# A change to a kernel

A Trainium2 kernel in raw Bass. Each change is traced through the code before it is run; then its result is given, and at the end why.

## The inputs

From the reference program:

~~~python
D_MODEL = 1024
BATCH = 1
SEQ = 256
DEPTH = 2
D_MIX = D_MODEL
HEAD_DIM = 64
A_HEADS = 6
A_DIM = A_HEADS * HEAD_DIM
IDX_HEADS = 4
IDX_DIM = 64
TOPK_MAX = 256
Q_BLOCK = 128
B_HEADS = 6
B_DK = 64
B_DV = 64
B_DIM = B_HEADS * B_DV
HGRN_CHUNK = 64
C_GROUPS = 4
C_DIM = D_MIX - A_DIM - B_DIM
C_GROUP_DIM = C_DIM // C_GROUPS
C_CHUNK = 128
ROPE_THETA = 10000.0
F_DENSE = 2816
N_EXPERTS = 8
TOP_K = 2
F_EXPERT = 3584
N_DENSE = (DEPTH + 1) // 2
N_MOE = DEPTH // 2
EPS = 1e-6
IN_WIDTHS = (A_DIM, HEAD_DIM, HEAD_DIM, IDX_HEADS * IDX_DIM, IDX_DIM, IDX_HEADS, B_HEADS * B_DK, B_HEADS * B_DK, B_HEADS * B_DV, B_HEADS * B_DV, 2 * C_DIM)
IN_DIM = sum(IN_WIDTHS)
NSA_HEADS = 6
NSA_KV_GROUPS = 2
NSA_REP = NSA_HEADS // NSA_KV_GROUPS
N_BRANCH = 3
CMP_LEN = 32
CMP_STRIDE = 16
CMP_HIDDEN = 2 * HEAD_DIM
SEL_BLOCK = 64
SEL_TOP_N = 16
WINDOW = 512
NSA_Q_BLOCK = 32
MLA_HEADS = 5
MLA_Q_RANK = 256
MLA_KV_RANK = 128
MLA_NOPE_DIM = 64
MLA_ROPE_DIM = 32
MLA_V_DIM = 64
def setup_inputs(seed=0):
    out = dict(first_inputs(seed))
    for name, value in second_inputs(seed + 1).items():
        if name != "x":
            out[name + "_2"] = value
    return out
def setup_inputs(seed=0):
    import zlib
    import numpy as np
    out = dict(_drawn_inputs(seed))
    spreads = {}
    factors = {'hgrn_out_norm': 5.238,
     'gmlp_vnorm_g': 7.005,
     'gmlp_vnorm_b': 5.12,
     'gmlp_b_s': 7.888,
     'ln1_gain_2': 2.981,
     'cmp_pos_k_2': 8.0,
     'cmp_pos_v_2': 11.847,
     'mla_q_norm_2': 8.0,
     'mla_kv_norm_2': 8.0,
     'ret_gn_gain_2': 6.437,
     'ln2_gain_2': 4.414}
    for name, (base, spread) in spreads.items():
        noise = np.random.default_rng([zlib.crc32(name.encode()), seed]).standard_normal(out[name].shape)
        drawn = base * np.exp(spread * noise) if base else spread * noise
        out[name] = __import__('jax').numpy.asarray(drawn.astype(out[name].dtype))
    for name, factor in factors.items():
        out[name] = (out[name] * factor).astype(out[name].dtype)
    return out
~~~

## The kernel

This version passes the check below. Parts that the changes do not touch are left out, as marked.

~~~python
from contextlib import ExitStack
import numpy as np
import concourse.bass as bass
from concourse import mybir
F32 = mybir.dt.float32
I32 = mybir.dt.int32
ALU = mybir.AluOpType
ACT = mybir.ActivationFunctionType
AX = mybir.AxisListType.X
P = 128
S = 256
D = 1024
# ... lines 13 to 19 left out
F_DENSE, F_EXPERT, D_FF, NE = 2816, 3584, 4096, 8
# ... lines 21 to 30 left out
    def add(name, a):
        a = np.asarray(a, np.float32)
        a = a.reshape(a.shape[0], -1)
        if a.shape[0] < P:
            a = np.concatenate([a, np.zeros((P - a.shape[0], a.shape[1]), np.float32)])
        CONST[name] = (sum(x.shape[1] for x in parts), a.shape[1])
        parts.append(a)
# ... lines 38 to 54 left out
    def rates(theta, dim, heads, at, width=P):
# ... lines 56 to 88 left out
    at = [0, 0, 0]
# ... lines 90 to 119 left out
    before = [("ada", 0, i) for i in range(4)]
    experts, after = [], []
# ... lines 122 to 157 left out
PLACE = {item: n for n, item in enumerate(BEFORE)}
# ... lines 159 to 162 left out
        self.known, self.names, self.last = known, {}, {}
    def up(self, engine, *name):
        self.last[engine] = self.last.get(engine, 0) + 1
        if name:
            assert (engine, *name) not in self.names, name
            self.names[(engine, *name)] = self.last[engine]
        return 1
    def at(self, engine, *name):
        if self.known is None:
            return 1
        return self.known[(engine, *name)]
    def now(self, engine):
        return self.last[engine]
def program(nc, given, out, known, stop=None, dumps=None):
    count = Counts(known)
    up, at, now = count.up, count.at, count.now
    with ExitStack() as ctx:
# ... lines 180 to 197 left out
        acc = ctx.enter_context(nc.psum_tensor("acc", [P, 4, 512], F32))
        wrk = ctx.enter_context(nc.psum_tensor("wrk", [P, 4, 512], F32))
# ... lines 200 to 219 left out
        freed_by_pe = sem("freed_by_pe")
        freed_by_dve = sem("freed_by_dve")
        pe_done, act_done = sem("pe_done"), sem("act_done")
        dve_done, pool_done = sem("dve_done"), sem("pool_done")
# ... lines 224 to 275 left out
        def slot_of(item):
            return ring[:, PLACE[item] % SLOTS, :]
# ... lines 278 to 282 left out
        def loads(item):
# ... lines 284 to 302 left out
            if kind in ("sgate", "srise"):
                n, first = P * d_pairs(item[1]), S * item[1]
# ... lines 305 to 384 left out
        def body_sync(sp):
# ... lines 386 to 400 left out
            if stop is None:
# ... lines 402 to 419 left out
                with sp.Fori(1, NE) as e:
                    which = sp.value_load(m_order[0:1, bass.ds(e, 1)], min_val=0, max_val=NE - 1)
# ... lines 422 to 437 left out
        ident, ones, headsum = K("ident"), K("ones"), K("headsum")
        rstd = mixT[:, 0, :]
        def settle(eng, name, s):
            eng.wait_ge(s, now(name))
# ... lines 442 to 530 left out
        def ada_vec_pe(pe, i, bank, bank_read):
# ... lines 532 to 540 left out
            for later in range(2):
                for q in range(4):
                    k = 2 * q + later
                    mm = pe.matmul(acc[32 * q:32 * q + 32, bank, :], weights[:, k, :], w[:, k, :], start=not later, stop=bool(later),
                                   skip_group_check=True)
# ... lines 546 to 551 left out
        def ada_sum_pe(pe, i, place, place_read):
# ... lines 553 to 555 left out
            for j in range(4):
                mm = pe.matmul(place[:, j:j + 1], part_sum[i % 2][:, j * P:(j + 1) * P], ones[:, 0:1], start=True, stop=True,
                               skip_group_check=True)
# ... lines 559 to 598 left out
        def ada_end_dve(dve, l, first, last):
            dve.wait_ge(pe_done, at("pe", "ada", 12 * l + last))
            a, b = 4 * first, 4 * last + 4
            dve.tensor_tensor(mods[:, l, a:b], ada_bank(12 * l + last)[:, a:b], columns("b_ada", 48 * l + a, b - a), ALU.add)\
               .then_inc(dve_done, up("dve", "mods", l, last))
# ... lines 604 to 629 left out
        def keep_busy_pe(pe, n, bank=acc):
# ... lines 631 to 662 left out
        def joint_norm_act(act, x_ready):
# ... lines 664 to 670 left out
            act.activation(first_spread, first_spread, ACT.Sqrt).then_inc(act_done, up("act", "first root"))
# ... lines 672 to 700 left out
        def project_pe(pe, tag, plan, i, bank, bank_read):
# ... lines 702 to 714 left out
            if i + 1 == len(plan) or plan[i + 1][1] != item:
                mm.then_inc(freed_by_pe, 1)
# ... lines 717 to 728 left out
        def project_act(act, tag, plan, i, bank):
            name, item, mode, cols, m, p0, places = plan[i]
            if i + 1 == len(plan) or plan[i + 1][1] != item:
                act.wait_ge(freed_by_pe, freeing(item))
# ... lines 733 to 777 left out
        def outproj_last_pe(pe, tag, item, h, ks):
# ... lines 779 to 785 left out
            mm.then_inc(freed_by_pe, 1)
        def residual_dve(dve, tag, gate_of, waits):
            for m in range(KD):
# ... lines 789 to 793 left out
                ins.then_inc(dve_done, up("dve", "residual", tag, m))
        def out_waits(tag, items):
            return [(freed_by_pe, freeing(items[m // 4])) if m % 4 >= 2 else (pe_done, at("pe", "out", tag, m | 1))
                    for m in range(KD)]
        Z = lambda o, *shape: carve(SCR, o, *shape)
# ... lines 799 to 820 left out
        def att_turn_pe(pe, tag, u, b):
# ... lines 822 to 830 left out
            mm.then_inc(pe_done, up("pe", "turned", tag, u))
# ... lines 832 to 914 left out
        def att_act(act, tag, branches, beside=lambda u: None):
            def exps(u, b):
                act.wait_ge(dve_done, at("dve", "masked", tag, u))
                if u >= 2:
                    act.wait_ge(pe_done, at("pe", "turned", tag, u - 2))
# ... lines 920 to 924 left out
            for u, b in enumerate(branches):
# ... lines 926 to 928 left out
                act.wait_ge(pe_done, at("pe", "turned", tag, u))
# ... lines 930 to 942 left out
        def plan1(l):
            items = [("in1", l, i) for i in range(len(IN1))]
# ... lines 945 to 1034 left out
        def gmlp_turn_pe(pe, l):
# ... lines 1036 to 1041 left out
            mm.then_inc(pe_done, up("pe", "ws turned", l))
        def gmlp_mix_pe(pe, l):
# ... lines 1044 to 1046 left out
            for j in range(2):
# ... lines 1048 to 1052 left out
                for p in range(2):
                    i, p0 = 2 * j + p, HD * p
                    mm = pe.matmul(acc[p0:p0 + HD, j, 0:S].rearrange("p (n t) -> p n t", n=2), ones[0:1, 0:HD],
                                   bs[:, i * P:(i + 1) * P].unsqueeze(1).broadcast_to([1, 2, P]), start=False, stop=True,
                                   skip_group_check=True)
                if j == 0:
                    mm.then_inc(pe_done, up("pe", "mixed", l, j))
                else:
                    mm.then_inc(freed_by_pe, 1)
# ... lines 1062 to 1084 left out
        def gmlp_turned_dve(dve, l):
            g_row, b_row, ws, bs, wsT = gmlp_parts(l)
            dve.wait_ge(pe_done, at("pe", "ws turned", l))
            dve.tensor_tensor(wsT, acc[:, 0, :].rearrange("p (g t) -> p g t", g=4),
                              K("upper").unsqueeze(1).broadcast_to([P, 4, P]), ALU.mult).then_inc(dve_done, up("dve", "wsT", l))
        def gmlp_out_dve(dve, l):
            for j in range(2):
                if j == 0:
                    dve.wait_ge(pe_done, at("pe", "mixed", l, 0))
                else:
                    dve.wait_ge(freed_by_pe, freeing(("gmlp", l)))
# ... lines 1096 to 1118 left out
        def turn_values_pe(pe, l):
# ... lines 1120 to 1123 left out
            mm.then_inc(pe_done, up("pe", "v turned", l))
# ... lines 1125 to 1135 left out
        def turn_keys_pe(pe, l):
# ... lines 1137 to 1141 left out
            mm.then_inc(pe_done, up("pe", "k turned", l))
        def kv_pe(pe, l, a):
# ... lines 1144 to 1150 left out
            for t in range(2):
                for turn in range(2):
                    for h in range(2):
                        r = HD * ((h + turn) % 2)
                        mm = pe.matmul(acc[HD * h:HD * h + HD, 2 + r // HD, S * t:S * t + S], r_kT[r:r + HD, 2 * a + t, HD * h:HD * h + HD],
                                       r_pick[4 * a + 2 * h + t][r:r + HD].rearrange("p b v -> p (b v)"), start=True, stop=True,
                                       skip_group_check=True)
# ... lines 1158 to 1181 left out
        def head_sums_pe(pe, l):
# ... lines 1183 to 1187 left out
            mm.then_inc(pe_done, up("pe", "o sums", l))
# ... lines 1189 to 1197 left out
        def turned_values_act(act, l):
            act.wait_ge(pe_done, at("pe", "v turned", l))
# ... lines 1200 to 1204 left out
        def turned_keys_act(act, l):
            act.wait_ge(pe_done, at("pe", "k turned", l))
# ... lines 1207 to 1288 left out
        def head_norm_dve(dve, l):
# ... lines 1290 to 1292 left out
            dve.wait_ge(pe_done, at("pe", "o sums", l))
# ... lines 1294 to 1315 left out
        PRODUCT = {1: wrk[:, 0, :], 2: wrk[:, 1, :], 5: wrk[:, 2, :], 6: acc[:, 0, :], 7: acc[:, 1, :], 3: acc[:, 2, :], 4: acc[:, 3, :]}
        UP_ORDER, LAST_ORDER = (1, 2, 5, 6, 7, 3, 4), (1, 6, 5, 7, 2, 4, 3)
# ... lines 1318 to 1340 left out
        def d_stationary(n):
            raw = d_blocks(n)
# ... lines 1343 to 1353 left out
        def dense_rise_pe(pe, n):
            stationary = d_stationary(n)
            moving = {1: hT[:, 0:4, 0:P], 2: hT[:, 4:8, 0:P], 3: token_sums[:, 3], 4: hT[:, 4:8, P:S],
# ... lines 1357 to 1372 left out
            mm.then_inc(freed_by_pe, 2)
        DENSE_TILES = DENSE_ACTS.rearrange("p h a s -> p (h a) s")
        DOWN_GROUPS = ffn_groups(F_DENSE)
        def dense_down_pe(pe, g):
            f, n = DOWN_GROUPS[g]
            last = g == len(DOWN_GROUPS) - 1
# ... lines 1379 to 1390 left out
            mm.then_inc(freed_by_pe, 1)
# ... lines 1392 to 1406 left out
        def dense_act(act):
            for n in range(D_RISES):
                w = P * d_pairs(d_unit(n))
                act.wait_ge(d_produced, 6 * n + 1)
                act.activation(d_kept[n % 2][:, 0:w], PRODUCT[1][:, 0:w], ACT.Copy).then_inc(d_first_kept, 1)
# ... lines 1412 to 1417 left out
        def d_weight_sums_dve(dve, n):
            raw = d_blocks(n)
# ... lines 1420 to 1422 left out
            for out_, a, b in ((t1, raw[0, 1], raw[0, 0]), (t3, raw[1, 1], raw[0, 1])):
                dve.tensor_tensor(out_, a, b, ALU.subtract).then_inc(d_first_sums, 1)
            for out_, a, b, wait in ((t2, raw[1, 1], t1, (d_first_sums, 2 * n + 1)), (t4, raw[1, 0], t2, (d_weight_sums, 2 * n + 1))):
                dve.wait_ge(*wait)
                dve.tensor_tensor(out_, a, b, ALU.subtract).then_inc(d_weight_sums, 1)
# ... lines 1428 to 1437 left out
        def d_combine_dve(dve, n):
# ... lines 1439 to 1444 left out
            first, v2, v3, v4 = split(d_kept[n % 2]), split(d_u2), split(d_u3), split(d_u4)
# ... lines 1446 to 1449 left out
            dve.tensor_tensor(z_(0, 0), p2, first, ALU.add).then_inc(d_combined, 1)
# ... lines 1451 to 1453 left out
            dve.tensor_tensor(v2, p6, first, ALU.add).then_inc(d_combined, 1)
            dve.wait_ge(d_combined, 7 * n + 2)
            dve.tensor_tensor(v4, p5, v2, ALU.add).then_inc(d_combined, 1)
            dve.wait_ge(d_produced, 6 * n + 5)
            dve.tensor_tensor(v3, p7, v2, ALU.add).then_inc(d_combined, 1)
            dve.wait_ge(d_combined, 7 * n + 4)
            dve.tensor_tensor(z_(1, 1), p5, v3, ALU.add).then_inc(d_combined, 1)
            dve.wait_ge(d_produced, 6 * n + 6)
            dve.tensor_tensor(z_(1, 0), p3, v4, ALU.add).then_inc(d_combined, 1)
            dve.wait_ge(freed_by_pe, freeing(d_room(n)))
            dve.tensor_tensor(z_(0, 1), p4, v3, ALU.add).then_inc(d_combined, 1)
# ... lines 1465 to 1472 left out
        def dense_dve(dve):
# ... lines 1474 to 1482 left out
            for m in range(KD):
                dve.wait_ge(*down_wait(m))
                dve.scalar_tensor_tensor(xT[:, m, :], accv[:, m, :], mods[:, 0, 40 + m:41 + m], xT[:, m, :], ALU.mult, ALU.add)\
                   .then_inc(dve_done, up("dve", "residual", ("ffn", 0), m))
# ... lines 1487 to 1576 left out
        def block1_pe(pe, l):
# ... lines 1578 to 1609 left out
            items = out_items("out1", l)
# ... lines 1611 to 1717 left out
        THIRTY = HD // 2
# ... lines 1719 to 1725 left out
        M_SIL, M_ACT, M_TURNED = Z(0, 768), Z(768, 768), Z(1536, 2, 768)
        L_SIL, L_ACT, L_TURNED = Z(9786, 512), Z(10298, 512), Z(10810, 2, 512)
# ... lines 1728 to 1753 left out
        def route_pe(pe):
            pe.wait_ge(*landing(("router",)))
            wr = slot_of(("router",))[:, 0:64].rearrange("p (k e) -> p k e", k=KD)
            for k in range(KD):
                pe.wait_ge(act_done, at("act", "h", ("ffn", 1), k))
                if k:
                    for t in range(2):
                        mm = pe.transpose(flat_acc[:, t * D + (k - 1) * P:t * D + k * P], hT[:, k - 1, t * P:(t + 1) * P], ident)
                    if k == 4:
                        mm.then_inc(pe_done, up("pe", "h half turned"))
# ... lines 1764 to 1766 left out
            mm.then_inc(freed_by_pe, 1)
            for t in range(2):
                mm = pe.transpose(flat_acc[:, t * D + 7 * P:t * D + 8 * P], hT[:, 7, t * P:(t + 1) * P], ident)
            mm.then_inc(pe_done, up("pe", "h turned"))
# ... lines 1771 to 1777 left out
        def route_act(act):
            by_token = flat_acc.rearrange("p (t d) -> p t d", t=2)
            act.wait_ge(pe_done, at("pe", "h half turned"))
# ... lines 1781 to 1784 left out
            act.wait_ge(pe_done, at("pe", "h turned"))
            act.activation(m_h[:, :, 512:D], by_token[:, :, 512:D], ACT.Copy).then_inc(act_done, up("act", "h tokens"))
        def route_dve(dve):
            dve.wait_ge(freed_by_pe, freeing(("router",)))
# ... lines 1789 to 1797 left out
                dve.tensor_tensor(m_cmp[2 + t], m_cmp[2 + t], K("before").rearrange("p (a b) -> p a b", a=NE), ALU.mult)\
# ... lines 1799 to 1850 left out
            dve.tensor_tensor(o_same, o_same, K("before").rearrange("p (a b) -> p a b", a=NE), ALU.mult).then_inc(ordered, 1)
# ... lines 1852 to 1884 left out
        def experts_any_pe(pe):
# ... lines 1886 to 1891 left out
            def rise(e, g, width):
# ... lines 1893 to 1895 left out
                for j in range(tiles_of(g)):
                    i = first_tile(g) + j
                    pe.wait_ge(ffn_act, e * UP_TILES + (base + i - 3))
                    for kind, lo in (("egate", 0), ("eup", S)):
# ... lines 1900 to 1906 left out
                        elif j == tiles_of(g) - 1:
                            mm.then_inc(freed_by_pe, len(expert_items(kind, g)))
                pe.wait_ge(ffn_act, e * UP_TILES + (base + first_tile(g) + tiles_of(g)))
                pe.transpose(wrk[:, 0, 0:P], ident, ident).then_inc(freed_by_pe, len(expert_items("eup", g)))
            def fall(e, g, blocks):
# ... lines 1912 to 1919 left out
                for item in expert_items("edown", g):
# ... lines 1921 to 1928 left out
                    mm.then_inc(freed_by_pe, 1)
# ... lines 1930 to 1959 left out
        def experts_any_act(act):
            n = len(EXPERT_GROUPS)
            def expert(e, blocks):
# ... lines 1963 to 1972 left out
                act.wait_ge(freed_by_pe, e * FREED + freeing(last_item("edown", n - 1)))
# ... lines 1974 to 1980 left out
        def experts_any_dve(dve):
# ... lines 1982 to 1986 left out
            def expert(e, blocks):
                width = blocks * P
                for i in range(UP_TILES):
                    g, j = i // 8, i % 8
                    if j == 0 and g >= 2:
                        dve.wait_ge(freed_by_pe, e * FREED + freeing(last_item("edown", g - 2)))
# ... lines 1993 to 2045 left out
        def experts_few_pe(pe):
            def arrive(e, item):
                at_ = PLACE[item]
                mine = (at_ - FIRST_EXPERT) // SLOTS + 1
                pe.wait_ge(landed[at_ % SLOTS], e * (16 * (len(EXPERTS) // SLOTS)) + (at_experts[at_ % SLOTS] + 16 * mine))
# ... lines 2051 to 2058 left out
            def rise(e, g):
                for kind, lo in (("egate", GATE_AT), ("eup", UP_AT)):
                    banks_read(e, g, kind)
                    for item in expert_items(kind, g):
# ... lines 2063 to 2068 left out
                        mm.then_inc(freed_by_pe, 1)
            def rise_light(e, g):
                n2, n4 = half_width(g), quarter_width(g)
                for kind, lo in (("egate", GATE_AT), ("eup", UP_AT)):
                    banks_read(e, g, kind)
                    for item in expert_items(kind, g):
# ... lines 2075 to 2082 left out
                        def quarters():
                            for k, at_ in item_ks(item):
                                for c in range(4):
                                    mm = pe.matmul(flat_wrk[quarter(c), lo + n2:lo + n2 + n4], hT[:, k, LIGHT:MIDDLE],
                                                   w[:, at_, c * n4:(c + 1) * n4], start=(k == 0 and n2 == 512), stop=(k == KD - 1),
                                                   skip_group_check=True)
# ... lines 2089 to 2097 left out
                        mm.then_inc(freed_by_pe, 1)
# ... lines 2099 to 2108 left out
            def fall(e, g):
                pe.wait_ge(light_ready, thin_slice(e, g) + 1)
                for item in expert_items("edown", g):
                    arrive(e, item)
                    w = expert_rows(item)
                    for h in range(2):
                        for j in range(4):
                            at_ = (4 * item[2] + j) * P
                            mm = pe.matmul(acc[:, h, :], H_TURNED[:, g % 2, at_:at_ + P], w[:, j, h * 512:(h + 1) * 512],
                                           start=(g == 0 and item[2] == 0 and j == 0), stop=(g == E_LAST and j == 3), skip_group_check=True)
                    mm.then_inc(freed_by_pe, 1)
            def fall_light(e, g):
                pe.wait_ge(light_ready, thin_slice(e, g) + 1)
                turned = (M_TURNED if middle(e) else L_TURNED)[:, g % 2, :]
                per_half, per_quarter = half_width(g) // P, quarter_width(g) // P
                for item in expert_items("edown", g):
                    arrive(e, item)
                    w = expert_rows(item)
                    def halves():
                        for j in range(4):
                            n = 4 * item[2] + j
                            at_ = (n % per_half) * P + (n // per_half) * HD
# ... lines 2131 to 2134 left out
                    def quarters():
                        for j in range(4):
                            n = 4 * item[2] + j
                            at_ = half_width(g) + (n % per_quarter) * P + (n // per_quarter) * THIRTY
# ... lines 2139 to 2150 left out
                    mm.then_inc(freed_by_pe, 1)
# ... lines 2152 to 2154 left out
            def scatter_half(e, half):
                if thin(e):
                    for i in range(2):
                        for d in range(2):
                            rows, at_ = rows_at(e, d), (2 * half + i) * P
# ... lines 2160 to 2163 left out
                        for d in range(2) if middle(e) else ():
                            rows, at_ = quarter(2 * d + half), 512 + i * P
# ... lines 2166 to 2169 left out
                else:
                    for i in range(4):
                        at_ = (4 * half + i) * P
# ... lines 2173 to 2218 left out
        def experts_few_act(act):
            def tokens(e):
# ... lines 2221 to 2233 left out
            def slices(e):
                for g in range(E_LAST + 1):
# ... lines 2236 to 2239 left out
                    turned, n = held_by(e)[2], thin_width(e, g)
                    act.activation(turned[:, g % 2, 0:n], flat_wrk[:, UP_AT:UP_AT + n], ACT.Copy).then_inc(light_ready, 1)
# ... lines 2242 to 2252 left out
        def experts_few_dve(dve):
# ... lines 2254 to 2268 left out
            def share(e, half):
# ... lines 2270 to 2309 left out
        def experts_pe(pe):
            pe.wait_ge(act_done, at("act", "h tokens"))
# ... lines 2312 to 2322 left out
        def experts_end_dve(dve):
# ... lines 2324 to 2328 left out
            for m in (0, 1, 4, 5, 2, 3, 6, 7):
                dve.wait_ge(last_share, 2 if m % 4 < 2 else 4)
                dve.scalar_tensor_tensor(xT[:, m, :], accv[:, m, :], mods[:, 1, 40 + m:41 + m], xT[:, m, :], ALU.mult, ALU.add)\
                   .then_inc(dve_done, up("dve", "residual", ("ffn", 1), m))
# ... lines 2333 to 2343 left out
        def plan2(l):
            items = [("in2", l, i) for i in range(len(IN2))]
# ... lines 2346 to 2350 left out
            def rows(name, i, c, n, place, func=ACT.Copy):
                return [(f"{name}{t}", items[i], f"t{t}", cols(i, c, n), n, 0, [(place[:, t, 0:n], func, 1.0)]) for t in range(2)]
# ... lines 2353 to 2408 left out
        def cmp_act(act, l):
            act.wait_ge(freed_by_pe, freeing(("cmp", l)))
            act.activation(n_kcT[:, 0:15], wrk[:, 1, 0:15], ACT.Copy).then_inc(act_done, up("act"))
            act.activation(n_vcT[0:15, :], wrk[0:15, 2, 0:P], ACT.Copy).then_inc(act_done, up("act", "compressed", l))
        def cmp_hidden_pe(pe, l):
            w1 = slot_of(("cmp", l)).rearrange("p (a j h) -> p a j h", a=2, j=16)
            pe.wait_ge(*landing(("cmp", l)))
            pe.wait_ge(dve_done, at("dve", "blocks", l))
            for turn in range(4):
                for a in range(2):
                    for q in range(4):
                        j = 4 * turn + q
                        mm = pe.matmul(wrk[32 * q:32 * q + 32, a, 0:P], n_blk[:, a, j, :], w1[:, a, j, :], start=(turn == 0), stop=(turn == 3),
                                       skip_group_check=True)
# ... lines 2423 to 2428 left out
        def cmp_out_pe(pe, l):
            w2 = slot_of(("mla", l))[:, 1600:1728]
            pe.wait_ge(*landing(("mla", l)))
            pe.wait_ge(act_done, at("act", "hidden", l))
            for g_ in range(2):
                mm = pe.matmul(wrk[HD * g_:HD * g_ + HD, 1, 0:15], w2[:, 0:HD], n_hid[:, 0, 15 * g_:15 * g_ + 15], start=True, stop=True)
            for g_ in range(2):
                mm = pe.matmul(wrk[0:15, 2, HD * g_:HD * g_ + HD], n_hid[:, 1, 15 * g_:15 * g_ + 15], w2[:, HD:P], start=True, stop=True)
            mm.then_inc(freed_by_pe, 1)
        def mla_entries(l):
            s = slot_of(("mla", l))
# ... lines 2440 to 2451 left out
        def latent_sums_pe(pe, l, bank, bank_read):
# ... lines 2453 to 2456 left out
            pe.matmul(acc[:, bank, S:2 * S], ones, l_tmp3[:, 2, :], start=True, stop=True).then_inc(pe_done, up("pe", "latent sums", l))
# ... lines 2458 to 2461 left out
        def latent_sums_dve(dve, l, bank):
            dve.wait_ge(pe_done, at("pe", "latent sums", l))
# ... lines 2464 to 2478 left out
        STEPS_FIRST = ("p nq0", "p nq1", "p nq2", "p nkc", "p nvc", "p nks", "r nkc", "p nvs0", "p nvs1", "r nks", "p nkw",
                       "r nq0", "p nvw0", "r nq1", "p nvw1", "r nkw", "p ng0", "r nq2", "p ng1", "p cq0", "p cq1")
        BESIDE = (("p ckv", "p kpe"), ("p rq0", "sums"), ("p rq1", "r kpe"), ("p rq2", "r rq0"), ("p rk0", "r rq1"),
# ... lines 2482 to 2491 left out
        def step_read(l, n):
# ... lines 2493 to 2497 left out
            if kind == "sums":
                return dve_done, at("dve", "latent mean squares", l)
            return dve_done, at("dve", "rope", rope_step(l, name)[0], name)
        def step_pe(pe, l, n):
# ... lines 2502 to 2506 left out
            elif kind == "r":
                tag, i, entry, ready = rope_step(l, name)
                rope_tile_pe(pe, tag, entry, bank, bank_read, ready)
            elif kind == "sums":
                latent_sums_pe(pe, l, bank, bank_read)
            else:
# ... lines 2513 to 2518 left out
                if name == entries[-1][0]:
                    mm.then_inc(freed_by_pe, 1)
                else:
                    mm.then_inc(pe_done, up("pe", "mla", l, name))
        def step_act(act, l, n):
# ... lines 2524 to 2527 left out
            elif kind == "m":
                entries = mla_entries(l)
                _, m, width, parts, place = [entry for entry in entries if entry[0] == name][0]
                if name == entries[-1][0]:
                    act.wait_ge(freed_by_pe, freeing(("mla", l)))
# ... lines 2533 to 2535 left out
        def step_dve(dve, l, n):
# ... lines 2537 to 2540 left out
            elif kind == "sums":
                latent_sums_dve(dve, l, 2 + n % 2)
        def steps_beside(u):
            first = len(STEPS_FIRST) + sum(len(steps) for steps in BESIDE[:u])
            return range(first, first + len(BESIDE[u])) if u < len(BESIDE) else ()
        def branches2(l):
            out = []
            for i, br, g_ in [(i, br, g_) for i in range(3) for br in range(3) for g_ in range(2)]:
# ... lines 2549 to 2557 left out
                out.append(dict(q=q, k=k, v=v, mask=K("cmp_hide") if br == 0 else K("causal"), kind="cmp" if br == 0 else "causal",
                                scale=float(HD) ** -0.5, gate=lambda t, c=3 * h + br: n_gate[:, t, c:c + 1], first=br == 0,
                                last=br == 2, head=2 * i + g_, p0=HD * (h % 2), place=mixT[HD * (h % 2):HD * (h % 2) + HD, h // 2, :],
# ... lines 2561 to 2563 left out
            for h in range(5):
                p0 = HD * (h % 2)
                out.append(dict(q=l_q[0:96, h, :], k=l_k[0:96, h, :], v=lambda t, h=h: l_v[:, t, HD * h:HD * h + HD],
                                mask=K("causal"), kind="causal", scale=96.0 ** -0.5, gate=None, first=True, last=True, p0=p0, head=6 + h,
# ... lines 2568 to 2576 left out
        def ret_pe(pe, l):
# ... lines 2578 to 2592 left out
            def values(heads):
# ... lines 2594 to 2597 left out
                for part in range(2):
                    for h in heads:
                        j, p0 = ret_at(h)
                        v, a = t_v[:, part, HD * h:HD * h + HD], t_a[h % 4]
                        if part == 0:
                            pe.matmul(acc[p0:p0 + HD, j, 0:S], v, a[:, 0:S], start=True, stop=False, skip_group_check=True)
                        else:
                            pe.matmul(acc[p0:p0 + HD, j, P:S], v, a[:, S:384], start=False, stop=True, skip_group_check=True)\
# ... lines 2606 to 2616 left out
            items = out_items("out2", l)
            outproj_first_pe(pe, items[1], 1, (2, 3), ATTENDED2)
            pe.wait_ge(act_done, at("act", "ret o", l))
            head_sums(t_q, "ret means")
            outproj_first_pe(pe, items[0], 0, (0, 1), ATTENDED2)
            pe.wait_ge(act_done, at("act", "ret squares", l))
            head_sums(t_k, "ret variances")
            outproj_first_pe(pe, items[0], 0, (2, 3), ATTENDED2)
            outproj_first_pe(pe, items[1], 1, (0, 1), ATTENDED2)
# ... lines 2626 to 2635 left out
        def ret_dve(dve, l):
            decay = slot_of(("decay", l))[:, 0:5 * 384].rearrange("p (h n) -> p h n", h=5)
# ... lines 2638 to 2650 left out
            for i, (rows, tiles, sums) in enumerate(parts):
                dve.scalar_tensor_tensor(t_q[rows, tiles, :], sums, -1.0 / HD, t_q[rows, tiles, :], ALU.mult, ALU.add)\
                   .then_inc(dve_done, up("dve", "ret centred", l) if i else up("dve"))
            dve.wait_ge(pe_done, at("pe", "ret variances", l))
            for i, (rows, tiles, sums) in enumerate(parts):
                dve.tensor_scalar(t_k[rows, tiles, :], sums, 1.0 / HD, EPS, ALU.mult, ALU.add)\
                   .then_inc(dve_done, up("dve", "ret spreads", l) if i else up("dve"))
            dve.wait_ge(act_done, at("act", "ret roots", l))
            for rows, tiles, sums in parts:
                dve.reciprocal(t_k[rows, tiles, :], t_k[rows, tiles, :]).then_inc(dve_done, up("dve"))
            settle(dve, "dve", dve_done)
            for rows, tiles, sums in parts:
# ... lines 2663 to 2675 left out
            root_act(act, at("dve", "mean square", tag), ("root", tag), late_rstd)
        def late_norm_pe(pe, tag):
            for k in range(KD):
                pe.wait_ge(act_done, at("act", "squares", tag, k))
                mm = pe.matmul(wrk[:, 3, 0:S], ones, late_squares[:, k, :], start=(k == 0), stop=(k == KD - 1))
            mm.then_inc(pe_done, up("pe", "sum of squares", tag))
        def late_norm_dve(dve, tag):
            dve.wait_ge(pe_done, at("pe", "sum of squares", tag))
            dve.tensor_scalar(late_rstd, wrk[:, 3, 0:S], 1.0 / D, EPS, ALU.mult, ALU.add).then_inc(dve_done, up("dve", "mean square", tag))
            inverse_root_dve(dve, ("root", tag), late_rstd)
            settle(dve, "dve", dve_done)
        N_UP = D_FF // 512
        ALL_ACTS = Z(0, 32, S)
        A4 = ALL_ACTS.rearrange("p (h a) s -> p h a s", h=2)
        z_sums = Z(8448, 2, 4, S)
        z_flat = Z(8448, 2, 1024)
# ... lines 2692 to 2697 stand in the diff
            kind, l, i = mlp_item(l, n)
            return kind + "room", l, i
        def up_blocks(l, i):
# ... lines 2701 to 2711 stand in the diff
            return PRODUCT[x][:, 0:S]
        def weights_at(l, n, i):
            return 4 * (2 * N_UP * l + n) + i
        def combined_at(l, i):
            return 7 * (N_UP * l + i)
        def produced_at(l, i, o):
            return 6 * (N_UP * l + i) + o + 1
        def rise_fast_pe(pe, l, i):
            item = ("sup", l, i)
            raw = up_blocks(l, i)
            ts = {n: weight_sum(l, i, n) for n in (1, 2, 3, 4)}
            stationary = {1: raw[0, 0], 2: raw[1, 0], 3: raw[1, 1], 4: ts[4], 5: ts[1], 6: ts[2], 7: ts[3]}
            moving = {1: hT[:, 0:4, 0:P], 2: hT[:, 4:8, 0:P], 3: token_sums[:, 3], 4: hT[:, 4:8, P:S],
                      5: token_sums[:, 0], 6: token_sums[:, 1], 7: token_sums[:, 2]}
            pe.wait_ge(*landing(item))
            for o, x in enumerate(UP_ORDER):
# ... lines 2728 to 2733 left out
                if x == 4:
                    pe.wait_ge(weights_summed, weights_at(l, i, 4))
                if i == 0 and x in (3, 5, 6):
                    pe.wait_ge(tokens_summed, 4 * l + {5: 1, 6: 3, 3: 4}[x])
                for t in range(2):
                    for k in range(4):
                        if i == 0 and t == 0 and x in (1, 2):
                            pe.wait_ge(act_done, at("act", "h", ("mlp", l), k if x == 1 else 4 + k))
                        mm = pe.matmul(up_region(x)[:, t * P:(t + 1) * P], stationary[x][:, k, t * P:(t + 1) * P], moving[x][:, k, :],
                                       start=(k == 0), stop=(k == 3), skip_group_check=True)
                if o < 6:
                    mm.then_inc(produced, 1)
            mm.then_inc(freed_by_pe, 2)
        def fall_fast_pe(pe, l, i):
            raw = down_blocks(l, i)
# ... lines 2749 to 2757 stand in the diff
            for x in LAST_ORDER if last else UP_ORDER:
                if x == 5:
                    pe.wait_ge(weights_summed, weights_at(l, n, 1))
                    pe.wait_ge(acts_summed, 4 * (N_UP * l + i) + 1)
                if x == 6:
                    pe.wait_ge(weights_summed, weights_at(l, n, 3))
                    pe.wait_ge(acts_summed, 4 * (N_UP * l + i) + 3)
                if x == 3:
                    pe.wait_ge(acts_summed, 4 * (N_UP * l + i) + 4)
                if x == 4:
                    pe.wait_ge(weights_summed, weights_at(l, n, 4))
# ... lines 2769 to 2780 stand in the diff
            for i in range(N_UP):
                fall_fast_pe(pe, l, i)
        def fallen_at(l, x):
            return 6 * l + LAST_ORDER.index(x) + 1
        def mlp_act(act, l):
            def square(i):
                act.wait_ge(z_ready, N_UP * l + i + 1)
                act.activation(A4[:, :, 2 * i:2 * i + 2, :], z_sums[:, i % 2].rearrange("p (h t) s -> p h t s", h=2), ACT.Square).then_inc(squared, 1)
            for i in range(N_UP):
                act.wait_ge(produced, produced_at(l, i, 0))
                act.activation(kept[:, i % 2, :], up_region(1), ACT.Copy).then_inc(first_kept, 1)
                if i:
                    square(i - 1)
            square(N_UP - 1)
            act.wait_ge(fallen, fallen_at(l, 1))
            act.activation(kept, PRODUCT[1].rearrange("p (a s) -> p a s", a=2), ACT.Copy).then_inc(first_kept, 1)
        def weight_sums_dve(dve, l, n):
            room = mlp_room(l, n)
            raw = up_blocks(l, n) if n < N_UP else down_blocks(l, n - N_UP)
# ... lines 2800 to 2802 left out
            if n < N_UP:
# ... lines 2804 to 2806 left out
            for out_, a, b, wait in ((t1, raw[0, 1], raw[0, 0], 0), (t3, raw[1, 1], raw[0, 1], 0), (t2, raw[1, 1], t1, 1), (t4, raw[1, 0], t2, 3)):
                if wait:
                    dve.wait_ge(weights_summed, weights_at(l, n, wait))
                for part in parts:
                    ins = dve.tensor_tensor(part(out_), part(a), part(b), ALU.subtract)
                ins.then_inc(weights_summed, 1)
        def token_sums_dve(dve, l):
            s1, s2, s3, s4 = (token_sums[:, i] for i in range(4))
            for k in (3, 7):
                dve.wait_ge(act_done, at("act", "h", ("mlp", l), k))
# ... lines 2817 to 2822 left out
        def act_sums_dve(dve, l, i):
            s1, s2, s3, s4 = (act_sums(i)[:, j] for j in range(4))
            low, high = (A4[:, h, 2 * i:2 * i + 2, :] for h in range(2))
            dve.wait_ge(squared, N_UP * l + (N_UP - 1 + i if i < 2 else i + 1))
            if i >= 2:
                dve.wait_ge(freed_by_pe, freeing(mlp_room(l, N_UP + i - 2)))
            base = 4 * (N_UP * l + i)
            dve.tensor_tensor(s1, low[:, :, P:S], high[:, :, P:S], ALU.add).then_inc(acts_summed, 1)
            dve.tensor_tensor(s3, low[:, :, 0:P], low[:, :, P:S], ALU.subtract).then_inc(acts_summed, 1)
            dve.wait_ge(acts_summed, base + 1)
            dve.tensor_tensor(s2, s1, low[:, :, 0:P], ALU.subtract).then_inc(acts_summed, 1)
            dve.wait_ge(acts_summed, base + 3)
            dve.tensor_tensor(s4, high[:, :, 0:P], s2, ALU.subtract).then_inc(acts_summed, 1)
        def combine_dve(dve, l, i):
# ... lines 2837 to 2840 left out
            p2, p5, p6, p7, p3, p4 = (two(up_region(x)) for x in UP_ORDER[1:])
            own = combined_at(l, i)
            first = two(kept[:, i % 2, :])
            v2, v3, v4 = two(u2), two(u3), two(u4)
            dve.wait_ge(first_kept, (N_UP + 1) * l + i + 1)
            if i >= 2:
                dve.wait_ge(squared, N_UP * l + i - 1)
            dve.wait_ge(produced, produced_at(l, i, 1))
            dve.tensor_tensor(z_(0, 0), p2, first, ALU.add).then_inc(combined, 1)
            dve.wait_ge(produced, produced_at(l, i, 3))
            dve.tensor_tensor(v2, p6, first, ALU.add).then_inc(combined, 1)
            dve.wait_ge(combined, own + 2)
            dve.tensor_tensor(v4, p5, v2, ALU.add).then_inc(combined, 1)
            dve.wait_ge(produced, produced_at(l, i, 4))
            dve.tensor_tensor(v3, p7, v2, ALU.add).then_inc(combined, 1)
            dve.wait_ge(combined, own + 4)
            dve.tensor_tensor(z_(1, 1), p5, v3, ALU.add).then_inc(combined, 1)
            dve.wait_ge(produced, produced_at(l, i, 5))
            dve.tensor_tensor(z_(1, 0), p3, v4, ALU.add).then_inc(combined, 1)
            dve.wait_ge(freed_by_pe, freeing(mlp_room(l, i)))
            dve.tensor_tensor(z_(0, 1), p4, v3, ALU.add).then_inc(combined, 1)
            dve.wait_ge(combined, own + 7)
            z = z_sums[:, i % 2]
            dve.scalar_tensor_tensor(z, z, 0.0, late_rstd.unsqueeze(1).broadcast_to([P, 4, S]), ALU.max, ALU.mult).then_inc(z_ready, 1)
        def mlp_end_dve(dve, l):
# ... lines 2866 to 2901 stand in the diff
                if i == N_UP - 1:
                    act_sums_dve(dve, l, 0)
                combine_dve(dve, l, i)
            for i in range(N_UP - 1):
                weight_sums_dve(dve, l, N_UP + 1 + i)
                act_sums_dve(dve, l, i + 1)
            mlp_end_dve(dve, l)
        def vec_cols(name, l):
            return lambda k: column(name, 8 * l + k)
        LATENTS_AT, SHARED_KEY_AT = 0, 11
        assert STEPS[-1] == "m mv1" and "p rg2" in STEPS[:steps_beside(SHARED_KEY_AT)[0]]
        def block2_pe(pe, l):
            tag = ("2", l)
            if l:
                norm_pe(pe, ("ln1", l))
            else:
# ... lines 2918 to 2933 left out
            late_norm_pe(pe, ("mlp", l))
            mlp_pe(pe, l)
        def block2_act(act, l):
            tag = ("2", l)
            if l:
                gained_norm_act(act, ("ln1", l), residual_of(("mlp", 0)))
# ... lines 2940 to 2961 left out
            late_norm_act(act, ("mlp", l), residual_of(("out2", l)), vec_cols("ln2_gain_2", l))
            mlp_act(act, l)
        def block2_dve(dve, l):
# ... lines 2965 to 2985 left out
            late_norm_dve(dve, ("mlp", l))
# ... lines 2987 to 2990 left out
        def end_act(act):
            x_ready = residual_of(("mlp", 1))
# ... lines 2993 to 3004 left out
        def end_pe(pe):
# ... lines 3006 to 3009 left out
            mm.then_inc(pe_done, up("pe", "end sums"))
            for t in range(2):
                for k in range(KD):
                    mm = pe.transpose(flat_acc[:, t * D + k * P:t * D + (k + 1) * P], hT[:, k, t * P:(t + 1) * P], ident)
                mm.then_inc(pe_done, up("pe", "result", t))
        def end_dve(dve):
            dve.wait_ge(pe_done, at("pe", "end sums"))
# ... lines 3017 to 3083 left out
def written(known, arrays, bacc):
    nc = bacc.Bacc("TRN2", target_bir_lowering=False, num_devices=1)
    given = {}
    for name, a in arrays.items():
# ... lines 3088 to 3090 left out
def kernel(**inputs):
# ... lines 3092 to 3097 left out
    r = _run(nc, [{f"in_{name}_dram": a for name, a in arrays.items()}], core_ids=[0])
    return r.results[0]["out_0_dram"]
~~~

## The check

Each version is built for the chip and then run in the instruction-level simulator with its race detector on. The run must end, and the outputs must be finite and agree with the reference within bounds. A version can fail by a data race, a semaphore race, a deadlock, NaN or inf, wrong values, a read of memory that it has not written, or a refusal by the build. The simulator fills memory that was never written with NaN and refuses most reads of bytes that still belong to an earlier tile. The race detector takes semaphore waits and drains, with what follows from them, as order. Queue order serves between TensorE's matmuls and transposes, except in the row-tile case below; on another engine it does not order a compute instruction's write after an earlier compute instruction's read, whatever the distance. It also counts as data races, when nothing orders them, two engines on one PSUM bank and 32-partition quadrant, reads included; two matmuls from different row tiles of one tiling mode into one bank and quadrant; and two Pool instructions in which different Q7 cores both read or both write the same 16 partitions, the cores being counted from each operand's start partition. A wait on an engine's compute instruction covers its earlier compute instructions. Most reads of SBUF or PSUM bytes last written under another tensor's name are refused, padding included.

## Change 1, to the kernel above

~~~diff
--- before.py
+++ after.py
@@ -2692,6 +2692,11 @@
         kept = Z(10496, 2, S)
         u2, u3, u4 = (Z(11008 + S * i, S) for i in range(3))
         w2, w3, w4 = (Z(11008 + 512 * i, 512) for i in range(3))
+        SHARE = {"11": z_flat[:, 0, 0:512], "22": z_flat[:, 0, 512:1024], "21": w3, "12": w4}
+        SHARE_TURNED = {"22": wrk[:, 3, :], "11": PRODUCT[1], "21": PRODUCT[6]}
+        LAST_TURNED = (PRODUCT[7], PRODUCT[3])
+        def share_place(which, j):
+            return LAST_TURNED[j // 2][:, (j % 2) * P:(j % 2 + 1) * P] if which == "12" else SHARE_TURNED[which][:, j * P:(j + 1) * P]
         def mlp_item(l, n):
             return ("sup", l, n) if n < N_UP else ("sdown", l, n - N_UP)
         def mlp_room(l, n):
@@ -2701,11 +2706,11 @@
             v = slot_of(("sup", l, i)).rearrange("p (k h c) -> p k h c", k=KD, h=2)
             return {(a, b): v[:, 4 * a:4 * a + 4, b, :] for a in range(2) for b in range(2)}
         def down_blocks(l, i):
-            v = slot_of(("sdown", l, i)).rearrange("p (h t b m x) -> p h t b m x", h=2, t=2, b=2, m=4)
+            v = slot_of(("sdown", l, i)).rearrange("p (h t b c) -> p h t b c", h=2, t=2, b=2)
             return {(a, b): v[:, a, :, b] for a in range(2) for b in range(2)}
         def weight_sum(l, n, i):
             v = slot_of(mlp_room(l, n))[:, (i - 1) * 1024:i * 1024]
-            return v.rearrange("p (k c) -> p k c", k=4) if n < N_UP else v.rearrange("p (t m x) -> p t m x", t=2, m=4)
+            return v.rearrange("p (k c) -> p k c", k=4) if n < N_UP else v.rearrange("p (t c) -> p t c", t=2)
         def act_sums(i):
             return z_flat[:, i % 2, :].rearrange("p (s t x) -> p s t x", s=4, t=2)
         def up_region(x):
@@ -2749,9 +2754,9 @@
             n = N_UP + i
             ts = {j: weight_sum(l, n, j) for j in (1, 2, 3, 4)}
             sums = act_sums(i)
-            stationary = {1: raw[0, 0], 2: raw[1, 0], 3: raw[1, 1], 4: ts[4], 5: ts[1], 6: ts[2], 7: ts[3]}
+            moving = {1: raw[0, 0], 2: raw[1, 0], 3: raw[1, 1], 4: ts[4], 5: ts[1], 6: ts[2], 7: ts[3]}
             low, high = (A4[:, h, 2 * i:2 * i + 2, :] for h in range(2))
-            moving = {1: low[:, :, 0:P], 2: high[:, :, 0:P], 3: sums[:, 3], 4: high[:, :, P:S], 5: sums[:, 0], 6: sums[:, 1], 7: sums[:, 2]}
+            tokens = {1: low[:, :, 0:P], 2: high[:, :, 0:P], 3: sums[:, 3], 4: high[:, :, P:S], 5: sums[:, 0], 6: sums[:, 1], 7: sums[:, 2]}
             last = i == N_UP - 1
             pe.wait_ge(*landing(("sdown", l, i)))
             pe.wait_ge(squared, N_UP * l + i + 1)
@@ -2769,12 +2774,30 @@
                 if i == 0:
                     pe.wait_ge(combined, combined_at(l, N_UP - 1) + LAST_READ[x])
                 for t in range(2):
-                    for m in range(4):
-                        mm = pe.matmul(PRODUCT[x][:, m * P:(m + 1) * P], stationary[x][:, t, m, :], moving[x][:, t, :],
-                                       start=(i == 0 and t == 0 and m == 0), stop=(last and t == 1), skip_group_check=True)
-                if last and x != LAST_ORDER[-1]:
+                    mm = pe.matmul(PRODUCT[x], tokens[x][:, t, :], moving[x][:, t, :],
+                                   start=(i == 0 and t == 0), stop=(last and t == 1), skip_group_check=True)
+                if last and x == LAST_ORDER[-1]:
+                    mm.then_inc(freed_by_pe, 2)
+                elif last:
                     mm.then_inc(fallen, 1)
-            mm.then_inc(freed_by_pe, 2)
+                if last and x == 4:
+                    turn_share_pe(pe, l, "22")
+                    turn_share_pe(pe, l, "11")
+                    turn_share_pe(pe, l, "21")
+            if last:
+                turn_share_pe(pe, l, "12")
+            else:
+                mm.then_inc(freed_by_pe, 2)
+        def turn_share_pe(pe, l, which):
+            for j in range(4):
+                if which != "12" or j % 2 == 0:
+                    pe.wait_ge(dve_done, at("dve", "share", l, which, j // 2 if which == "12" else 0))
+                at_ = share_place(which, j)
+                mm = pe.transpose(at_, SHARE[which][:, j * P:(j + 1) * P], ident)
+                if which == "12" and j % 2:
+                    mm.then_inc(pe_done, up("pe", "share turned", l, which, j // 2))
+            if which != "12":
+                mm.then_inc(pe_done, up("pe", "share turned", l, which))
         def mlp_pe(pe, l):
             for i in range(N_UP):
                 rise_fast_pe(pe, l, i)
@@ -2866,36 +2889,39 @@
             def four(v):
                 return v.rearrange("p (m x) -> p m x", m=4)
             x11, x21, x12, x22 = (xT[:, 4 * b:4 * b + 4, tok * P:(tok + 1) * P] for b in range(2) for tok in range(2))
-            p = {x: four(PRODUCT[x]) for x in UP_ORDER}
-            first = four(kept.rearrange("p a s -> p (a s)"))
-            v2, v3, v4 = (four(v) for v in (w2, w3, w4))
-            def add(out_, a, b):
-                dve.tensor_tensor(out_, a, b, ALU.add).then_inc(dve_done, up("dve"))
+            p = PRODUCT
+            first = kept.rearrange("p a s -> p (a s)")
+            turned = {which: four(v) for which, v in SHARE_TURNED.items()}
+            def add(out_, a, b, *name):
+                dve.tensor_tensor(out_, a, b, ALU.add).then_inc(dve_done, up("dve", *name))
             dve.wait_ge(first_kept, (N_UP + 1) * l + N_UP + 1)
-            add(x11, first, x11)
             dve.wait_ge(fallen, fallen_at(l, 6))
-            add(v2, p[6], first)
+            add(w2, p[6], first)
             settle(dve, "dve", dve_done)
             dve.wait_ge(fallen, fallen_at(l, 5))
-            add(v4, p[5], v2)
-            add(x22, p[5], x22)
-            settle(dve, "dve", dve_done)
-            add(x12, v4, x12)
+            add(w4, p[5], w2)
             dve.wait_ge(fallen, fallen_at(l, 7))
-            add(v3, p[7], v2)
-            settle(dve, "dve", dve_done)
-            add(x21, v3, x21)
-            add(x22, v3, x22)
+            add(w3, p[7], w2)
+            settle(dve, "dve", dve_done)
+            add(SHARE["22"], p[5], w3, "share", l, "22", 0)
             dve.wait_ge(fallen, fallen_at(l, 2))
-            add(x11, p[2], x11)
-            settle(dve, "dve", dve_done)
+            add(SHARE["11"], p[2], first, "share", l, "11", 0)
             dve.wait_ge(fallen, fallen_at(l, 4))
+            add(w3, p[4], w3, "share", l, "21", 0)
+            dve.wait_ge(pe_done, at("pe", "share turned", l, "22"))
+            add(x22, turned["22"], x22)
+            dve.wait_ge(pe_done, at("pe", "share turned", l, "11"))
+            add(x11, turned["11"], x11)
+            dve.wait_ge(pe_done, at("pe", "share turned", l, "21"))
             for j in range(4):
-                dve.tensor_tensor(x21[:, j, :], p[4][:, j, :], x21[:, j, :], ALU.add).then_inc(dve_done, up("dve", "residual", ("mlp", l), j))
+                add(x21[:, j, :], turned["21"][:, j, :], x21[:, j, :], "residual", ("mlp", l), j)
             dve.wait_ge(freed_by_pe, freeing(mlp_room(l, 2 * N_UP - 1)))
+            for j in range(2):
+                add(w4[:, j * S:(j + 1) * S], p[3][:, j * S:(j + 1) * S], w4[:, j * S:(j + 1) * S], "share", l, "12", j)
             for j in range(4):
-                dve.tensor_tensor(x12[:, j, :], p[3][:, j, :], x12[:, j, :], ALU.add)\
-                   .then_inc(dve_done, up("dve", "residual", ("mlp", l), 4 + j))
+                if j % 2 == 0:
+                    dve.wait_ge(pe_done, at("pe", "share turned", l, "12", j // 2))
+                add(x12[:, j, :], share_place("12", j), x12[:, j, :], "residual", ("mlp", l), 4 + j)
         def mlp_dve(dve, l):
             for i in range(N_UP):
                 weight_sums_dve(dve, l, i + 1)
~~~

### Trace

1. Hunks in order.
 - Hunk 1 adds `SHARE` (two halves of `z_flat[:, 0]`, plus `w3` and `w4`), `SHARE_TURNED` (wrk bank 3, PRODUCT[1] = wrk 0, PRODUCT[6] = acc 0), `LAST_TURNED` (acc 1, acc 2) and `share_place`.
 - Hunk 2 regroups the down weights and their sums as 512 columns per t.
 - Hunk 3 swaps operands: activations become stationary (`tokens`), weights moving.
 - Hunk 4 emits one 512-column matmul per t, moves `fallen` and `freed_by_pe`, and adds `turn_share_pe` with waits on `dve_done` and increments of `pe_done`.
 - Hunk 5 rewrites `mlp_end_dve`: sums in token layout, then additions of the transposed sums into `xT`.

2. Shapes and product. `tokens[x][:, t, :]` is [128, 128] and `moving[x][:, t, :]` is [128, 512]; the output `PRODUCT[x]` is [128, 512] fp32, which is one bank. `matmul` gives `lhsT.T @ rhs`, so the result is tokens by channels. Four transposes of 128 columns turn it to channels by tokens, which is what `x11[:, m, :]` holds. Merging `m x` into `c` moves no bytes, since 4 × 128 = 512 stays contiguous; `weight_sums_dve` still subtracts elementwise. Shapes close.

3. Flags. Formerly `start` was set only for t = 0, m = 0 because four groups shared a bank. Now there is one group per bank: start at i = 0, t = 0, stop at i = 7, t = 1. Sixteen accumulations, one clear. This closes.

4. Algebra. Old: x11 += first + p2; v2 = p6 + first; v4 = p5 + v2; v3 = p7 + v2; x22 += p5 + v3; x21 += v3 + p4; x12 += v4 + p3. New: `SHARE["11"]` = p2 + first, `SHARE["22"]` = p5 + w3, w3 = p4 + w3, w4 = p3 + w4 with w4 = p5 + w2. These are the same sums.

5. Counts. `LAST_ORDER` is (1, 6, 5, 7, 2, 4, 3). In the last fall `fallen` rises after the first six: 1→1, 6→2, 5→3, 7→4, 2→5, 4→6, six per layer as `fallen_at` has it. For x = 3 `freed_by_pe` rises by 2; for i < 7 the `else` gives 2. In total 2 per item, as before. These close.

6. Deadlock? TensorE after x = 4 waits for share 22, 11 and 21. They need `fallen` for 7, 2 and 4, all incremented before the turn calls. DVE then needs "share turned" 22, 11, 21, which TensorE gives before x = 3. DVE waits for freed, which x = 3 raises before `turn_share_pe(pe, l, "12")`. For "12", DVE issues both additions before its first `pe_done` wait. No cycle.

7. PSUM banks. Does the turn of "11" into wrk 0 meet ACT's copy of PRODUCT[1]? DVE waits `first_kept` before share 11, and TensorE waits share 11: ordered. "21" goes into acc 0, whose reader `add(w2, p[6], first)` precedes the share. "22" goes into wrk 3; its printed use is the late norm, read by `late_norm_dve` earlier on DVE, whose completion share 22 covers. "12": j = 0, 1 go to acc 1 (p7 was read long before); j = 2, 3 go to acc 2 after `share 12, 1`, when both DVE reads of p3 are complete. DVE reads acc 1 only after "share turned 12, 0", and TensorE is then on acc 2. While TensorE writes acc 2 for x = 3, DVE reads wrk 3, wrk 0 and acc 0. No collision.

8. `z_flat[:, 0]`. `act_sums(6)` lived there (6 % 2 = 0) and fall 6 read it. Share 22 is written after `fallen` for 7 in fall 7; matmuls complete in program order, so the reads of fall 6 are over. Fall 7 reads `z_flat[:, 1]`. DVE's own read of s2 in `act_sums_dve(6)` ended before `acts_summed` let fall 6 finish. This closes.

9. Now the DVE neighbours over `w2`, `w3`, `w4`. The instructions in order:
 - a: `add(w2, p[6], first)`, settle.
 - b: `add(w4, p[5], w2)`.
 - c: `add(w3, p[7], w2)`, settle: a, b and c complete.
 - d: `add(SHARE["22"], p[5], w3, "share", l, "22", 0)` reads `w3`.
 - wait `fallen` for 2; e: `add(SHARE["11"], p[2], first, ...)`.
 - wait `fallen` for 4; f: `add(w3, p[4], w3, "share", l, "21", 0)` writes `w3`.
 The reads of d and f after c are ordered by the settle. Is f's write ordered after d's read of the same 512 columns?

10. Candidates for that order. Between d and f there is no `settle`; the old `settle` after `add(x11, p[2], x11)` went away with its block. The two waits are on `fallen`. Its values 5 and 6 come from TensorE matmuls x = 2 and x = 4 of the last fall. Does TensorE wait on d before them? The wait `at("dve", "share", l, "22", ...)` sits in `turn_share_pe`, called only after x = 4 and after `mm.then_inc(fallen, 1)`. The printed waits before x = 2 and x = 4 are on `weights_summed` at position 4 and, for i = 0, `combined`; both precede d. So nothing carries d's completion to f. The wait on "share turned 22", which would carry it, comes after f.

11. Does queue order serve? The check says that on an engine other than TensorE queue order does not order a write after an earlier read, whatever the distance. Instruction e standing between therefore does not help. The Trainium skill's VectorE page describes a DRAIN as a start-to-start gap, not a visibility fence; its measurements concern a read after a write, and it gives no guarantee for this pair. By the detector's terms d's read and f's write are unordered. The addresses are identical: Z(11008 + 512, 512) for w3.

12. Remaining DVE pairs. b's w4 was settled before the halves of "12"; each half is its own range, read and written by one instruction. `w2` is not rewritten. `x21`, `x12`, `x11` and `x22` are each touched once here. TensorE's reads of w3 in turn "21" wait for f. Later readers of `xT` wait on residual counts, issued after the additions to x11 and x22, so these are covered. No second fault.

13. Forecast. Values, counts, banks and flags hold. What remains is the write of `w3` by the "share 21" addition after the "share 22" addition reads it, with no semaphore between. The pair stands in straight-line code and occurs for each layer, so the detector should meet it on any schedule: a data race in SBUF.

Verdict before the run: it fails with a data race (chance of passing: 7 in 100).

### Result

The version passed the check. It also gave the right result on a Trainium2 chip.

## Why change 1 passed

A near version failed with a data race:

~~~text
PsumBankConflict: PSUM bank conflict (core 0): DVE READ(acc) and the earlier PE WRITE(acc) both use PSUM bank 1, partitions 0-31, and nothing orders them: the earlier instruction is PE instruction #6214 and engine DVE is only synchronized with PE instructions through #6212.
Prior Instruction I-11656 :  PE Matmult out=[dt.float32@acc_set+896:[[2048, 128], [1, 128]]] in=[dt.float32@const_set:[[1709, 128], [1, 128]], dt.float32@scratch_set+12416:[[13200, 128], [1, 128]]] start_tensor_calc=True stop_tensor_calc=True is_transpose=True tile_size=(128, 128) tile_position=(0, 0)  update:S[pe_done]++1
[cut]
~~~

From that version to this one:

~~~diff
--- before.py
+++ after.py
@@ -2694,5 +2694,8 @@
         w2, w3, w4 = (Z(11008 + 512 * i, 512) for i in range(3))
         SHARE = {"11": z_flat[:, 0, 0:512], "22": z_flat[:, 0, 512:1024], "21": w3, "12": w4}
-        SHARE_TURNED = {"22": wrk[:, 3, :], "11": PRODUCT[1], "21": PRODUCT[6], "12": PRODUCT[7]}
+        SHARE_TURNED = {"22": wrk[:, 3, :], "11": PRODUCT[1], "21": PRODUCT[6]}
+        LAST_TURNED = (PRODUCT[7], PRODUCT[3])
+        def share_place(which, j):
+            return LAST_TURNED[j // 2][:, (j % 2) * P:(j % 2 + 1) * P] if which == "12" else SHARE_TURNED[which][:, j * P:(j + 1) * P]
         def mlp_item(l, n):
             return ("sup", l, n) if n < N_UP else ("sdown", l, n - N_UP)
@@ -2790,5 +2793,6 @@
                 if which != "12" or j % 2 == 0:
                     pe.wait_ge(dve_done, at("dve", "share", l, which, j // 2 if which == "12" else 0))
-                mm = pe.transpose(SHARE_TURNED[which][:, j * P:(j + 1) * P], SHARE[which][:, j * P:(j + 1) * P], ident)
+                at_ = share_place(which, j)
+                mm = pe.transpose(at_, SHARE[which][:, j * P:(j + 1) * P], ident)
                 if which == "12" and j % 2:
                     mm.then_inc(pe_done, up("pe", "share turned", l, which, j // 2))
@@ -2918,5 +2922,5 @@
                 if j % 2 == 0:
                     dve.wait_ge(pe_done, at("pe", "share turned", l, "12", j // 2))
-                add(x12[:, j, :], turned["12"][:, j, :], x12[:, j, :], "residual", ("mlp", l), 4 + j)
+                add(x12[:, j, :], share_place("12", j), x12[:, j, :], "residual", ("mlp", l), 4 + j)
         def mlp_dve(dve, l):
             for i in range(N_UP):
~~~

The likeliest place to break was the "12" share, moved in two halves while DVE already reads the first. In the near version all four transposes went to `PRODUCT[7]`, acc bank 1. DVE read columns of that bank after "share turned", "12", 0 while TensorE wrote j = 2 and 3. The message fits: `acc_set+896` is 512 + 384, bank 1, j = 3, and `scratch_set+12416` is `w4` + 384. DVE was synchronized only through #6212, likely the j = 1 transpose; #6214 is j = 3. The columns were disjoint, but the check and the PSUM page both forbid two engines in one bank and quadrant with nothing ordering them.

Here `LAST_TURNED = (PRODUCT[7], PRODUCT[3])` with `share_place` sends j = 2, 3 to acc bank 2. TensorE writes there only after `pe.wait_ge(dve_done, at("dve", "share", l, which, j // 2 ...))` for half 1, so both DVE reads of `p[3]` are complete. DVE reads bank 2 only after "share turned", "12", 1.

The pair the trace blamed, the read and later in-place write of `w3`, is in this version and was accepted. No message says why. On the chip, the TensorE and PSUM pages give VectorE's queue as a strict FIFO; the result was right.

The trace in hindsight. Step 13 went wrong, in forecasting a race from the pair that step 11 found unordered. The facts of steps 9 and 10 stand: between `add(SHARE["22"], p[5], w3, ...)` and `add(w3, p[4], w3, ...)` no printed semaphore carries the first one's completion. Step 13 turned that into a near certain race by applying the check's sentence on a write after an earlier read. The pass contradicts that for this pair.

What went unweighed is that the writer itself reads exactly the same `w3` range before writing it. A detector that keeps the latest read per engine would then compare the write with its own read; this is a guess, not run.

Step 11 was right that the VectorE page gives no guarantee for this pair, but it left out part of the evidence. That page's warning concerns a read after a write; for a write after a read, the strict FIFO of the TensorE and PSUM pages and the VectorE page's statement that the next op normally starts only once the pipe empties point to safety, although the page adds that an op not held starts earlier.

Step 7 was right and closed the real risk, the one the near version failed on.

To carry over. When a PSUM result is handed over in halves, put the halves in different banks or order the second write after the first read, since disjoint columns do not help. An in-place update over exactly the range an earlier instruction of the same VectorE queue read was accepted here, so that pattern alone did not justify a near certain forecast of a race.
